# A change to a kernel

A Trainium2 kernel in Tile. Each change is traced through the code before it is run; then its result is given, and at the end why.

## The inputs

From the reference program:

~~~python
D_MODEL = 1024
BATCH = 1
SEQ = 1024
DEPTH = 2
GRID_W = 64
CTX_LEN = 256
N_EVEN = (DEPTH + 1) // 2
N_ODD = DEPTH // 2
EPS = 1e-6
CHUNK = 64
HA = 8
DKA = 64
DVA = 64
WA = HA * DVA
HB = 8
PB = 64
D_INNER = HB * PB
N_GROUPS = 2
D_STATE = 128
CONV_W = 5
XBC_DIM = D_INNER + 2 * N_GROUPS * D_STATE
REC_SPLITS = (HA * DKA, HA * DKA, HA * DKA, WA, WA, D_INNER, D_INNER, N_GROUPS * D_STATE, N_GROUPS * D_STATE, HB, HB)
IN_COLS = 3 * HA * DKA + 2 * WA + 2 * D_INNER + 2 * N_GROUPS * D_STATE + 2 * HB
H_C = 8
NOPE = 128
ROPE = 64
VH = 128
Q_LORA = 384
KV_LORA = 256
ROPE_THETA = 10000.0
Q_BLOCK = 128
ATTN_SCALE = 1.0 / math.sqrt(NOPE + ROPE)
N_EXPERTS = 16
EXPERT_FF = 1024
CAP_FACTOR = 2
kernel_name = 'hybrid_hgrn2_ssd_mla_ecmoe_diffusion'
~~~

The reference program's inputs, by name, type and shape:

~~~text
x: float32 [1, 1024, 1024]
c: float32 [1, 1024]
ctx: float32 [1, 256, 1024]
c_ctx: float32 [1024]
w_mod: float32 [2, 1024, 6144]
b_mod: float32 [2, 6144]
norm_mix: float32 [2, 1024]
norm_ffn: float32 [2, 1024]
norm_out: float32 [1024]
w_in: float32 [1, 1024, 4112]
w_out_rec: float32 [1, 1024, 1024]
conv_w: float32 [1, 5, 1024]
conv_b: float32 [1, 1024]
lb_gamma: float32 [2, 2, 512]
dt_bias: float32 [1, 2, 8]
a_log: float32 [1, 2, 8]
d_skip: float32 [1, 8]
hgrn_norm: float32 [1, 512]
mamba_norm: float32 [1, 512]
w_dq: float32 [1, 1024, 384]
q_norm: float32 [1, 384]
w_uq: float32 [1, 384, 1536]
w_dkv: float32 [1, 1024, 256]
kv_norm: float32 [1, 256]
w_ukv: float32 [1, 256, 2048]
w_kr: float32 [1, 1024, 64]
w_o: float32 [1, 1024, 1024]
w_router: float32 [2, 1024, 16]
w_gate: float32 [2, 16, 1024, 1024]
w_up: float32 [2, 16, 1024, 1024]
w_down: float32 [2, 16, 1024, 1024]
~~~

## The kernel

This version passes the check below. Parts that the changes do not touch are left out, as marked.

~~~python
import math
from contextlib import ExitStack
import numpy as np
import concourse.bass as bass
import concourse.tile as tile
from concourse import mybir
from concourse.masks import make_identity
F32 = mybir.dt.float32
F32R = mybir.dt.float32r
I32 = mybir.dt.int32
U32 = mybir.dt.uint32
U8 = mybir.dt.uint8
BF16 = mybir.dt.bfloat16
AF = mybir.ActivationFunctionType
OP = mybir.AluOpType
AX = mybir.AxisListType
PSUM = bass.MemoryType.PSUM
D = 1024
KT = 8
TC = 256
TL = 1024
T = TC + TL
NT = T // 128
# ... lines 24 to 29 stand in the diff
        self.scratch = scratch
    def bcast_rows(self, ap_row, n, parts=128):
        return bass.AP(tensor=ap_row.tensor, offset=ap_row.offset, ap=[[0, parts], [1, n]])
    def mm3(self, out, a, b, first, last, skip=False):
        mm = self.nc.tensor.matmul
        mm(out, a[0], b[0], start=first, stop=False, skip_group_check=skip)
        mm(out, a[0], b[1], start=False, stop=False, skip_group_check=skip)
        mm(out, a[1], b[0], start=False, stop=last, skip_group_check=skip)
# ... lines 38 to 40 left out
    def rstd(self, pool, ss, n, width):
        nc = self.nc
        v = pool.tile([128, n], F32, name="rs_v", bufs=3)
        nc.vector.tensor_scalar(v, ss, 1.0 / width, EPS, op0=OP.mult, op1=OP.add)
        r = pool.tile([128, n], F32, name="rs_r", bufs=3)
        nc.gpsimd.tensor_tensor(r, v, self.mhalf[:, :n], op=OP.pow)
        return r
    def constants(self):
        nc, io = self.nc, self.io
        c = self.c = self.ctx.enter_context(self.tc.tile_pool(name="consts", bufs=1))
        self.ident = c.tile([128, 128], F32, name="ident")
        make_identity(nc, self.ident)
        self.mhalf = c.tile([128, 32], F32, name="mhalf")
        nc.vector.memset(self.mhalf, -0.5)
# ... lines 55 to 68 left out
        nc, io = self.nc, self.io
# ... lines 70 to 90 left out
        nc, io = self.nc, self.io
# ... lines 92 to 106 left out
    def gla_constants(self, pool):
        nc, io = self.nc, self.io
# ... lines 109 to 117 left out
        self.zero = pool.tile([128, 32], F32, name="zero")
# ... lines 119 to 123 left out
        nc, io = self.nc, self.io
# ... lines 125 to 135 left out
    def mod_round(self, l, r, pool, psum, ptag, wtile=None, column=False):
        nc, io = self.nc, self.io
        ps = psum.tile([128, 512], F32, name="mod", tag=ptag)
        small = dict(tag="wraw", bufs=2) if pool is self.wp else dict(bufs=1)
        bm = pool.tile([128, 512], F32, name="bm", **small)
        b = io["b_mod"]
        nc.gpsimd.dma_start(bm, bass.AP(tensor=b.tensor, offset=b.offset + l * 6 * D + 2048 * r,
                                        ap=[[512, 4], [0, 32], [1, 512]]))
        for k in range(KT):
            w = wtile() if wtile else pool.tile([128, 2048], F32, name="wm", bufs=3)
            nc.sync.dma_start(w, io["w_mod"][l, 128 * k:128 * k + 128, 2048 * r:2048 * r + 2048])
# ... lines 147 to 158 stand in the diff
            src = p.rearrange("p (c j r) -> p j c r", c=4, r=32)
            dst = self.modT[l].rearrange("p (v i j c) -> p v i j c", v=2, i=2, c=4)
            for i in range(2):
                for v in range(2):
                    nc.vector.tensor_copy(dst[:, v, i], src[:, 2 * v:2 * v + 2, :, i])
                nc.vector.scalar_tensor_tensor(self.G[l][:, i, :], self.modT[l][:, 16 + 8 * i:24 + 8 * i], 1.0,
                                               self.gnT[:, 8 * l:8 * l + 8], op0=OP.add, op1=OP.mult)
    def a_transposed(self, l, groups, load, pool, psum, ahi, alo, ptag="tp", base=0):
        nc = self.nc
        for i, tiles in groups:
            xs = []
            n = len(tiles)
            ss = pool.tile([128, n], F32, name="ss", bufs=2)
            for j, t in enumerate(tiles):
# ... lines 173 to 175 left out
                nc.scalar.activation(junk, x, AF.Square, accum_out=ss[:, j:j + 1])
                xs.append(x)
            r = self.rstd(pool, ss, n, D)
            for j in range(n):
                nc.vector.tensor_scalar(xs[j], xs[j], r[:, j:j + 1], None, op0=OP.mult)
            for k in range(KT):
# ... lines 182 to 187 left out
                nc.vector.tensor_scalar(a[:, :w], p[:, :w], self.G[l][:, i, k:k + 1],
                                        self.modT[l][:, 8 * i + k:8 * i + k + 1], op0=OP.mult, op1=OP.add)
                self.split(ahi[:, k, o], alo[:, k, o], a[:, :w])
    def first_input(self, pool, psum, wp, wtile):
        nc = self.nc
        raw = pool.tile([128, KT, T], F32, name="xnt")
        groups = ((1, [0, 1]), (0, [2, 3, 4, 5]), (0, [6, 7, 8, 9]))
        for i, tiles in groups:
            n = len(tiles)
            o = slice(128 * tiles[0], 128 * tiles[0] + 128 * n)
            xs = []
            ss = pool.tile([128, n], F32, name="ss", bufs=2)
            for j, t in enumerate(tiles):
# ... lines 201 to 203 left out
                nc.scalar.activation(junk, x, AF.Square, accum_out=ss[:, j:j + 1])
                xs.append(x)
            r = self.rstd(pool, ss, n, D)
            for j in range(n):
                nc.vector.tensor_scalar(xs[j], xs[j], r[:, j:j + 1], None, op0=OP.mult)
            for k in range(KT):
                p = psum.tile([128, 512], F32, name="tp", tag="tp", bufs=2)
# ... lines 211 to 217 stand in the diff
                nc.vector.tensor_scalar(raw[:, k, o], raw[:, k, o], self.G[0][:, i, k:k + 1],
                                        self.modT[0][:, 8 * i + k:8 * i + k + 1], op0=OP.mult, op1=OP.add)
                self.split(self.ahi[:, k, o], self.alo[:, k, o], raw[:, k, o])
# ... lines 221 to 224 left out
    def wslot(self, wp, n, dt=F32R):
        return wp.tile([128, n], dt, name="w", tag="w", bufs=4)
    def token_major(self, kind, half, wp, psum):
        nc = self.nc
        w_in = self.io["w_in"][0].rearrange("(k p) n -> p k n", p=128)
        j = "igz".index(kind)
        col = 1536 + 512 * j + 256 * half
        hi = self.wslot(wp, KT * 256).rearrange("p (k n) -> p k n", n=256)
        lo = self.wslot(wp, KT * 256).rearrange("p (k n) -> p k n", n=256)
        for q in range(4):
            raw = wp.tile([128, 2, 256], F32, name="wraw", bufs=2)
            ks = slice(2 * q, 2 * q + 2)
            nc.sync.dma_start(raw, w_in[:, ks, col:col + 256])
            self.split(hi[:, ks, :], lo[:, ks, :], raw)
        for t in range(NT):
            ps = psum.tile([128, 512], F32, name="mm", tag="mm")
            o = slice(128 * t, 128 * t + 128)
# ... lines 242 to 247 stand in the diff
                nc.vector.tensor_mul(tm, ps[:, :256], tm)
            nc.gpsimd.dma_start(self.igz[2 * half:2 * half + 2, :, t, 128 * j:128 * j + 128]
                                .rearrange("c p n -> p c n"), tm.rearrange("p (c n) -> p c n", c=2))
    def raw_steps(self, wp, psum):
        nc = self.nc
        w = self.wslot(wp, 2 * KT * 16).rearrange("p (j k n) -> p j k n", j=2, n=16)
        raw = wp.tile([128, KT, 16], F32, name="draw", tag="wraw", bufs=2)
        nc.sync.dma_start(raw, self.io["w_in"][0].rearrange("(k p) n -> p k n", p=128)[:, :, 4096:4112])
        self.split(w[:, 0], w[:, 1], raw)
        ps = psum.tile([128, 512], F32, name="mm", tag="mm")
        for t in range(NT):
            o = slice(128 * t, 128 * t + 128)
# ... lines 260 to 265 stand in the diff
        n16 = [128, NT, 16]
        dt = self.dt
        tmp = self.slot("sp").rearrange("p (j t h) -> p j t h", t=NT, h=16)
        w = lambda name: tmp[:, ("sp_u", "sp_w", "sp_d", "sp_l", "sp_r").index(name)]
        nc.vector.tensor_add(dt, dt, self.dtb[:, None, :].to_broadcast(n16))
# ... lines 271 to 273 left out
        nc.vector.tensor_scalar(w1, u, 1.0, None, op0=OP.add)
# ... lines 275 to 280 left out
        nc.vector.scalar_tensor_tensor(l, d, 0.0, l, op0=OP.is_gt, op1=OP.mult)
        nc.vector.scalar_tensor_tensor(d, d, 0.0, u, op0=OP.is_equal, op1=OP.mult)
        nc.vector.tensor_add(l, l, d)
        nc.vector.scalar_tensor_tensor(dt, dt, 0.0, l, op0=OP.max, op1=OP.add)
# ... lines 285 to 287 left out
        nc.vector.scalar_tensor_tensor(self.la, dt, -1.0, self.alog[:, None, :].to_broadcast(n16),
                                       op0=OP.mult, op1=OP.mult)
        nc.vector.tensor_scalar(self.lndt, dt, 1e-37, None, op0=OP.max)
        nc.scalar.activation(self.lndt, self.lndt, AF.Ln)
        self.dt2 = pool.tile([128, NT, 8], F32, name="dt2")
        nc.vector.tensor_add(self.dt2, dt[:, :, 0:8], dt[:, :, 8:16])
        ps = psum.tile([128, 2, 512], F32, name="sA", tag="sA")[:, 0]
        for j, m in enumerate((self.le, self.ge, self.gt, self.lt, self.ones, self.ones)):
            nc.tensor.matmul(ps[:, 80 * j:80 * j + 80].rearrange("p (t h) -> p t h", h=8), m,
                             self.la[:, :, 8 * (j % 2):8 * (j % 2) + 8], start=True, stop=True)
        self.ex = pool.tile([128, 3, 2, NT, 8], F32, name="ex")
        nc.scalar.activation(self.ex.rearrange("p a d t h -> p (a d t h)"), ps[:, :480], AF.Exp)
        for d in range(2):
            nc.vector.tensor_mul(self.ex[:, 1, d], self.ex[:, 1, d], dt[:, :, 8 * d:8 * d + 8])
    def project_t(self, wp, psum, col, evac):
        nc = self.nc
        w_in = self.io["w_in"][0].rearrange("(k p) n -> p k n", p=128)
        w = self.wslot(wp, 2 * KT * 128).rearrange("p (j k n) -> p j k n", j=2, n=128)
        hi, lo = w[:, 0], w[:, 1]
        for q in range(2):
            raw = wp.tile([128, 4, 128], F32, name="craw", tag="wraw", bufs=2)
            ks = slice(4 * q, 4 * q + 4)
            nc.sync.dma_start(raw, w_in[:, ks, col:col + 128])
            self.split(hi[:, ks, :], lo[:, ks, :], raw)
        for o, n in GROUPS:
            ps = psum.tile([128, 512], F32, name="mm", tag="mm")
# ... lines 314 to 324 stand in the diff
            nc.vector.memset(u[:, lo_:hi_], 0.0)
# ... lines 326 to 332 stand in the diff
            s = o if o == 0 else o + 4
            nc.vector.tensor_scalar(y, u[:, s:s + n], w(0), None, op0=OP.mult)
# ... lines 335 to 348 stand in the diff
            p = psum.tile([128, 512], F32, name="tp", tag="tp")
            o = slice(128 * b, 128 * b + 128)
            for j, src in enumerate((*xt, bt)):
# ... lines 352 to 359 stand in the diff
        x_of = lambda b: xtok[b // 5][:, b % 5, :]
        hs = slice(4 * g, 4 * g + 4)
        h64 = lambda ap: ap.rearrange("p (h v) -> p h v", v=64)
        head = lambda ap: ap[:, :, None].to_broadcast([128, 4, 64])
        two = lambda: psum.tile([128, 2, 512], F32, name="sA", tag="sA")
        def gained(d, b, p):
            xw = work.tile([128, 256], F32, name="xw", bufs=2)
            nc.vector.tensor_mul(h64(xw), h64(x_of(b)), head(self.ex[:, 1, d, b, hs]))
            nc.tensor.matmul(p, btok[:, b, :], xw, start=True, stop=True)
        def update(d, b, s_in, s_out, p):
            if s_in is None:
# ... lines 371 to 374 left out
        sb_of = lambda b: sb[b // 5][:, b % 5, :]
        order = [1, 0] + list(range(9, 1, -1))
        for j0 in range(0, NT - 1, 3):
# ... lines 378 to 388 stand in the diff
            nc.tensor.matmul(pc, bt[:, o], ct[:, o], start=True, stop=True)
            cb = work.tile([128, 128], F32, name="cb", bufs=2)
            nc.vector.tensor_mul(cb, pc, self.offd)
            dg = work.tile([128, 1], F32, name="dg", bufs=2)
            jk = work.tile([128, 128], F32, name="jk", tag="L", bufs=4)
            nc.vector.scalar_tensor_tensor(jk, pc, 1.0, self.ident, op0=OP.mult, op1=OP.mult, accum_out=dg)
# ... lines 395 to 400 stand in the diff
                    nc.scalar.activation(L, lm, AF.Copy, scale=self.la[:, b, q:q + 1])
                    nc.vector.scalar_tensor_tensor(L, self.ident, self.lndt[:, b, q:q + 1], L, op0=OP.mult, op1=OP.add)
                    nc.tensor.matmul(pd[:, 128 * h:128 * h + 128], L, wm, start=(d == 0), stop=(d == 1))
# ... lines 404 to 417 stand in the diff
            for d in range(2):
                if st[d] is not None:
                    nc.tensor.matmul(p[:, 0, 256 * d:256 * d + 256], ct[:, o], st[d], start=True, stop=True)
            if b < NT - 1:
# ... lines 422 to 425 left out
            if b < NT - 1:
# ... lines 427 to 430 left out
            nc.vector.tensor_mul(h64(y), h64(x_of(b)), head(co))
            nc.vector.tensor_add(y, y, py)
            for d in range(2):
                if st[d] is not None:
# ... lines 435 to 439 left out
            else:
# ... lines 441 to 443 left out
                nc.sync.dma_start(z.rearrange("p (c n) -> p c n", n=128),
                                  self.igz[:, :, b, 256:384].rearrange("c p n -> p c n"))
                nc.vector.tensor_mul(yf[:, :256], yf[:, :256], z[:, :256])
                nc.vector.tensor_mul(yf[:, 256:], y, z[:, 256:])
                ss = work.tile([128, 1], F32, name="yss", bufs=2)
                nc.scalar.activation(z, yf, AF.Square, accum_out=ss)
# ... lines 450 to 469 stand in the diff
        res = []
        for d, k in enumerate(ks):
            lb = lambda j: self.lb[:, j, 4 * d + c:4 * d + c + 1]
            b = self.slot(f"b{d}")
            nc.scalar.activation(b, k, AF.Ln, scale=lb(1), bias=lb(0))
            nc.vector.tensor_scalar(k, k, lb(2), lb(1), op0=OP.mult, op1=OP.add)
            if d == 0:
                nc.vector.tensor_tensor_scan(b, self.reset, b, 0.0, op0=OP.mult, op1=OP.add)
                ref, last = 32, 63
            else:
                nc.vector.tensor_tensor_scan(b[:, ::-1], self.reset, b[:, ::-1], 0.0, op0=OP.mult, op1=OP.add)
                ref, last = 31, 0
            ga = work.tile([128, 3, 20], F32, name=f"ga{d}", bufs=2)
            br = work.tile([128, 20], F32, name="br", bufs=2)
            nc.vector.tensor_copy(br, b[:, ref:T:64])
            nc.vector.tensor_sub(ga[:, 0], b[:, last:T:64], br)
            nc.vector.tensor_copy(ga[:, 1], b[:, last:T:64])
            nc.vector.tensor_copy(ga[:, 2], br)
            nc.scalar.activation(ga, ga, AF.Exp)
            nc.vector.tensor_sub(c64(b), c64(b), br[:, :, None].to_broadcast([128, 20, 64]))
            for o, n in GROUPS:
                e = work.tile([128, 512], F32, name="e", bufs=2)
                nc.scalar.activation(e[:, :n], b[:, o:o + n], AF.Exp, scale=-1.0)
                nc.vector.tensor_mul(k[:, o:o + n], k[:, o:o + n], e[:, :n])
            nc.scalar.activation(b, b, AF.Exp)
# ... lines 495 to 514 stand in the diff
                ro = slice(64 * (n % 2), 64 * (n % 2) + 64)
                for h in range(2):
# ... lines 517 to 524 stand in the diff
                    s2 = work.tile([128, 64], F32, name=f"vs{d}", bufs=2)
                    nc.vector.scalar_tensor_tensor(s2, s, ga[:, 1, n:n + 1], w, op0=OP.mult, op1=OP.add)
# ... lines 527 to 539 stand in the diff
                lo_ = slice(128 * blk + 64 * (j // 2), 128 * blk + 64 * (j // 2) + 32)
                hi_ = slice(lo_.start + 32, lo_.start + 64)
                both = slice(lo_.start, hi_.stop)
# ... lines 543 to 545 left out
                    parts = ((32, 32, 0, hi_), (0, 32, 1, lo_), (96, 32, 1, hi_), (64, 32, None, lo_))
                so = slice(128 * blk + 32 * j, 128 * blk + 32 * j + 32)
                for h in range(2):
# ... lines 549 to 567 stand in the diff
                ops = []
                for half in range(2):
                    n = 2 * blk + half
# ... lines 571 to 601 stand in the diff
        return t
    def out_weights(self, pool, w):
# ... lines 604 to 610 left out
    def mod_rows(self, l, i, pool):
# ... lines 612 to 616 left out
        nc.vector.scalar_tensor_tensor(g, g, 1.0, nf, op0=OP.add, op1=OP.mult)
        return m2, g, sh
    def residual(self, l, rows, o, x_src, x_dst, h_dst, pool):
# ... lines 620 to 628 left out
        ss = pool.tile([128, 1], F32, name="rss", bufs=2)
        nc.scalar.activation(h, xm, AF.Square, accum_out=ss)
# ... lines 631 to 638 left out
        for half in range(2):
# ... lines 640 to 700 left out
    def experts(self, l, routes, hs, xs, m5s, ring, pool, psum):
        nc, io = self.nc, self.io
# ... lines 703 to 709 left out
        def prep(e):
            xg = pool.tile([128, D], F32, name="xg", bufs=2)
            gather(hs[0], routes[0][0][:, e:e + 1], xg)
            xt = [pool.tile([128, KT, 128], F32R, name=f"xt{j}", bufs=2) for j in range(2)]
# ... lines 714 to 730 left out
        def gate_up(e, half, q, x, acc, cg):
            xt, xct = x
# ... lines 733 to 817 left out
    def tail(self, l, w_out, fetch, streams):
        tc, nc, io = self.tc, self.nc, self.io
        with tc.tile_pool(name=f"m{l}c", bufs=1, reuse_waits="tile") as mc, \
                tc.tile_pool(name=f"m{l}r", bufs=1, reuse_waits="tile") as ring:
            aff = [mc.tile([NE, n], F32, name=f"aff{n}") for n in (TL, TC)[:len(streams)]]
            with tc.tile_pool(name=f"m{l}m", bufs=1, reuse_waits="tile") as pool, \
                    tc.tile_pool(name=f"m{l}p", bufs=1, space=PSUM, reuse_waits="tile") as psum:
# ... lines 825 to 847 left out
            with tc.tile_pool(name=f"m{l}x", bufs=1, reuse_waits="tile") as pool, \
                    tc.tile_pool(name=f"m{l}q", bufs=1, space=PSUM, reuse_waits="tile") as psum:
# ... lines 850 to 863 left out
        for half in range(2):
# ... lines 865 to 878 left out
    def rope(self, pool, out, x, cs, n):
# ... lines 880 to 883 left out
        for ax in range(2):
# ... lines 885 to 887 left out
            t1, t2 = t[0][:, :, ax, :], t[1][:, :, ax, :]
# ... lines 889 to 894 left out
    def split_weight(self, pool, name, src, shape, bufs=1, view=None):
        raw = pool.tile(shape, F32, name=name + "r", bufs=bufs)
        dst = raw if view is None else view(raw)
# ... lines 898 to 904 left out
        nc, io = self.nc, self.io
# ... lines 906 to 936 left out
    def latent_tile(self, lat, t, acc, gains, cs, wqr, pool, psum):
# ... lines 938 to 942 left out
        ss = pool.tile([128, 2], F32, name="lss", bufs=2)
# ... lines 944 to 980 left out
    def attention(self, lat, pool, psum):
        nc, io = self.nc, self.io
# ... lines 983 to 987 left out
        for hp in range(4):
# ... lines 989 to 998 left out
            for h in (2 * hp, 2 * hp + 1):
# ... lines 1000 to 1027 left out
                for qp in range(4):
                    pt = [pool.tile([128, NT, 256], F32R, name=f"pt{j}", bufs=2) for j in range(2)]
                    for half in range(2):
                        q = slice(256 * qp + 128 * half, 256 * qp + 128 * half + 128)
                        s = psum.tile([128, 3, 512], F32, name="s", tag="s", bufs=2)
                        for b, o, n in ((0, 0, 512), (1, 512, 512), (2, 1024, 256)):
                            ks = slice(o, o + n)
# ... lines 1035 to 1060 left out
                    o = pool.tile([128, 256], F32, name="oh", bufs=2)
                    nc.scalar.activation(o, p[:, :256], AF.Copy)
                    nc.gpsimd.dma_start(self.od[h, :, 256 * qp:256 * qp + 256], o)
    def layer1(self):
        tc = self.tc
        with tc.tile_pool(name="l1c", bufs=1, reuse_waits="tile") as pc:
# ... lines 1067 to 1070 left out
            with tc.tile_pool(name="l1a", bufs=1, reuse_waits="tile") as pool, \
                    tc.tile_pool(name="l1p", bufs=1, space=PSUM, reuse_waits="tile") as psum:
                self.latents(lat, pool, psum)
            with tc.tile_pool(name="l1h", bufs=1, reuse_waits="tile") as pool, \
                    tc.tile_pool(name="l1s", bufs=1, space=PSUM, reuse_waits="tile") as psum:
                self.attention(lat, pool, psum)
    def final_norm(self):
        nc = self.nc
        with self.tc.tile_pool(name="fin", bufs=1, reuse_waits="tile") as pool:
            g = self.row_const(pool, "no", self.io["norm_out"])
            for t in range(8):
# ... lines 1082 to 1085 left out
                ss = pool.tile([128, 1], F32, name="fss", bufs=4)
# ... lines 1087 to 1110 left out
    def _layer0(self, stop):
        tc, nc = self.tc, self.nc
        self.igz = self.scratch("igz", [4, 128, NT, 384])
        self.y0 = self.scratch("y0", [T, 256])
        self.ocat = self.scratch("ocat", [T, D])
        with tc.tile_pool(name="l0a", bufs=1) as pa, \
                tc.tile_pool(name="l0ps", bufs=1, space=PSUM) as psum:
            class PS:
                def tile(_, shape, dt, name=None, tag=None, bufs=2):
                    return psum.tile(shape, dt, name=name, tag=tag, bufs=2)
            ps = PS()
            self.ahi = pa.tile([128, KT, T], F32R, name="ahi")
            self.alo = pa.tile([128, KT, T], F32R, name="alo")
            self.dt = pa.tile([128, NT, 16], F32, name="dt")
# ... lines 1125 to 1182 stand in the diff
    ang = np.stack([pos // 64, pos % 64], 1).astype(np.float32)[:, :, None] * inv
    return np.concatenate([np.cos(ang).reshape(TL, 32), np.sin(ang).reshape(TL, 32)], 1).astype(np.float32)
_INS = ["x", "c", "ctx", "c_ctx", "w_mod", "b_mod", "norm_mix", "norm_ffn", "norm_out", "w_in", "w_out_rec",
        "conv_w", "conv_b", "lb_gamma", "dt_bias", "a_log", "d_skip", "hgrn_norm", "mamba_norm", "w_dq", "q_norm",
        "w_uq", "w_dkv", "kv_norm", "w_ukv", "w_kr", "w_o", "w_router", "w_gate", "w_up", "w_down"]
def kernel(**inputs):
    import concourse.bacc as _bacc
    from concourse.bass_utils import run_bass_kernel_spmd as _run
    nc = _bacc.Bacc("TRN2", target_bir_lowering=False, num_devices=1)
    arrays, io = {}, {}
    for name in _INS:
        a = np.ascontiguousarray(inputs[name])
        arrays[f"in_{name}"] = a
        io[name] = nc.dram_tensor(f"in_{name}", a.shape, mybir.dt.from_np(a.dtype), kind="ExternalInput").ap()
    arrays["rope"] = rope_table()
    io["rope"] = nc.dram_tensor("rope", (TL, 64), F32, kind="ExternalInput").ap()
    out = nc.dram_tensor("out", (1, TL, D), F32, kind="ExternalOutput").ap()
    with tile.TileContext(nc) as tc:
        Kernel(tc, io, out, lambda name, shape, dt=F32: tc.dram_tile(shape, dt, name=name)).build()
    r = _run(nc, [arrays], core_ids=[0])
    return r.results[0]["out"]
~~~

## The check

Each version is built for the chip and then run in the instruction-level simulator with its race detector on. The run must end, and the outputs must be finite and agree with the reference within bounds. A version can fail by a data race, a semaphore race, a deadlock, NaN or inf, wrong values, a read of memory that it has not written, or a refusal by the build. The simulator fills memory that was never written with NaN and refuses most reads of bytes that still belong to an earlier tile. Tile gives a tile its slot at its first write; tiles of one tag take their slots in the order in which the code first writes them, while other ready work may be reordered; a deadlock over slots is found when the kernel is built.

## Change 1, to the kernel above

~~~diff
--- before.py
+++ after.py
@@ -24,6 +24,30 @@
 EPS = 1e-6
 NE = 16
 GROUPS = ((0, 256), (256, 512), (768, 512))
+class Beside:
+    def __init__(self):
+        self.queue, self.ended = [], set()
+    def add(self, name, gen):
+        self.queue.append((name, gen))
+    def step(self):
+        name, gen = self.queue[0]
+        for us in gen:
+            return us
+        self.queue.pop(0)
+        self.ended.add(name)
+        return 0.0
+    def run(self, us):
+        while us > 0 and self.queue:
+            us -= self.step()
+    def until(self, name):
+        while name not in self.ended:
+            self.step()
+    def drain(self):
+        while self.queue:
+            self.step()
+    def cover(self, chain):
+        for us in chain:
+            self.run(us)
 class Kernel:
     def __init__(self, tc, io, out, scratch):
         self.tc, self.nc, self.io, self.out = tc, tc.nc, io, out
@@ -147,12 +171,14 @@
             for j in range(4):
                 nc.tensor.matmul(ps[32 * j:32 * j + 32, :], self.sT[:, k, :], w[:, 512 * j:512 * j + 512],
                                  start=(k == 0), stop=(k == KT - 1), skip_group_check=True)
+            yield 1.0
         mv = pool.tile([128, 512], F32, name="mv", **small)
         nc.vector.tensor_add(mv, ps, bm)
         for i in range(2):
             dst = self.mods[l, i, 2048 * r:2048 * r + 2048].rearrange("(j f) -> j f", f=512)
             nc.gpsimd.dma_start(dst, mv[i::32, :])
         if column:
+            yield 1.0
             p = psum.tile([128, 512], F32, name="tp", tag="tp", bufs=2)
             for c in range(4):
                 nc.tensor.transpose(p[:, 128 * c:128 * c + 128], mv[:, 128 * c:128 * c + 128], self.ident)
@@ -211,7 +237,8 @@
                 for j in range(n):
                     nc.tensor.transpose(p[:, 128 * j:128 * j + 128], xs[j][:, 128 * k:128 * k + 128], self.ident)
                 nc.scalar.activation(raw[:, k, o], p[:, :128 * n], AF.Copy)
-        self.mod_round(0, 0, pool, psum, "mm", wtile, column=True)
+        for _ in self.mod_round(0, 0, pool, psum, "mm", wtile, column=True):
+            pass
         for i, tiles in groups:
             o = slice(128 * tiles[0], 128 * tiles[0] + 128 * len(tiles))
             for k in range(KT):
@@ -242,6 +269,7 @@
             for k in range(KT):
                 self.mm3(ps[:, :256], (self.ahi[:, k, o], self.alo[:, k, o]), (hi[:, k, :], lo[:, k, :]),
                          k == 0, k == KT - 1)
+                yield 0.33
             tm = wp.tile([128, 256], F32, name="tm", bufs=2)
             nc.scalar.activation(tm, ps[:, :256], AF.Copy if kind == "i" else AF.Sigmoid)
             if kind == "z":
@@ -260,6 +288,7 @@
             for k in range(KT):
                 self.mm3(ps[:, 16 * t:16 * t + 16], (self.ahi[:, k, o], self.alo[:, k, o]),
                          (w[:, 0, k, :], w[:, 1, k, :]), k == 0, k == KT - 1)
+            yield 0.7
         nc.vector.tensor_copy(self.dt.rearrange("p t n -> p (t n)"), ps[:, :16 * NT])
     def step_sizes(self, pool, work, psum):
         nc = self.nc
@@ -314,11 +343,12 @@
             for k in range(KT):
                 self.mm3(ps[:, :n], (hi[:, k, :], lo[:, k, :]),
                          (self.ahi[:, k, o:o + n], self.alo[:, k, o:o + n]), k == 0, k == KT - 1)
+                yield n / 790.0
             evac(o, n, ps[:, :n])
     def slot(self, name, n=T):
         t = self.slots.tile([128, T + 8], F32, name=name, tag="slot", bufs=self.nslots)
         return t[:, :n]
-    def conv_col(self, wp, psum, ct):
+    def conv_col(self, wp, psum, ct, out):
         nc = self.nc
         u = self.slot(f"c{ct}", T + 8)
         for lo_, hi_ in ((0, 2), (258, 262), (1286, 1288)):
@@ -326,7 +356,7 @@
         def evac(o, n, p):
             s = 2 + o if o == 0 else 6 + o
             nc.scalar.activation(u[:, s:s + n], p, AF.Copy)
-        self.project_t(wp, psum, 3072 + 128 * ct, evac)
+        yield from self.project_t(wp, psum, 3072 + 128 * ct, evac)
         w = lambda j: self.colp[:, 8 * j + ct:8 * j + ct + 1]
         for o, n in GROUPS:
             y = self.cwork.tile([128, 512], F32, name="cy", bufs=1)[:, :n]
@@ -335,14 +365,10 @@
             for j in range(1, 5):
                 nc.vector.scalar_tensor_tensor(y, u[:, s + j:s + j + n], w(j), y, op0=OP.mult, op1=OP.add)
             nc.scalar.activation(u[:, o:o + n], y, AF.Silu, bias=self.colp[:, 40 + ct:41 + ct])
-        return u[:, :T]
-    def ssd_columns(self, g, wp, psum):
-        ct = self.conv_col(wp, psum, 6 + g)
-        bt = self.conv_col(wp, psum, 4 + g)
-        return ct, bt, [self.conv_col(wp, psum, 2 * g + j) for j in range(2)]
-    def ssd_turn(self, cols, psum):
-        nc = self.nc
-        ct, bt, xt = cols
+        out[ct] = u[:, :T]
+    def ssd_turn(self, g, cols, out, psum):
+        nc = self.nc
+        ct, bt, xt = cols[6 + g], cols[4 + g], (cols[2 * g], cols[2 * g + 1])
         btok = self.slot("btok").rearrange("p (t n) -> p t n", n=128)
         xtok = [self.slot(f"xtok{j}").rearrange("p (t n) -> p t n", n=256) for j in range(2)]
         for b in range(NT):
@@ -352,8 +378,9 @@
                 nc.tensor.transpose(p[:, 128 * j:128 * j + 128], src[:, o], self.ident)
             nc.scalar.activation(xtok[b // 5][:, b % 5, :], p[:, :256], AF.Copy)
             nc.scalar.activation(btok[:, b, :], p[:, 256:384], AF.Copy)
+            yield 1.0
         sb = [self.slot(f"sb{j}").rearrange("p (t n) -> p t n", n=256) for j in range(2)]
-        return ct, bt, btok, xtok, sb
+        out.extend((ct, bt, btok, xtok, sb))
     def ssd_scan(self, g, cols, work, psum):
         nc = self.nc
         ct, bt, btok, xtok, sb = cols
@@ -378,11 +405,13 @@
             part = [(j, order[j]) for j in range(j0, j0 + 3)]
             p = two()
             ps = (p[:, 0, 0:256], p[:, 0, 256:512], p[:, 1, 0:256])
+            yield 1.0
             for (j, b), q in zip(part, ps):
                 gained(1, b, q)
             for (j, b), q in zip(part, ps):
                 update(1, b, sb_of(b) if j else None, sb_of(order[j + 1]), q)
-        def kernel_of(b):
+            yield 1.0
+        def kernel_of(b, res):
             o = slice(128 * b, 128 * b + 128)
             p = two()
             pd, pc = p[:, 0], p[:, 1, 0:128]
@@ -395,6 +424,8 @@
             co = work.tile([128, 4], F32, name="co", bufs=2)
             nc.vector.scalar_tensor_tensor(co, self.dt2[:, b, hs], dg, self.dsk[:, hs], op0=OP.mult, op1=OP.add)
             for h in range(4):
+                if h % 2 == 0:
+                    yield 1.2
                 for d, (lm, wm) in enumerate(((self.gt, self.le), (self.lt, self.ge))):
                     q = 8 * d + 4 * g + h
                     L = work.tile([128, 128], F32, name="L", bufs=4)
@@ -404,14 +435,16 @@
             m = work.tile([128, 4, 128], F32, name="m", bufs=2)
             nc.scalar.activation(m, pd.rearrange("p (h t) -> p h t", t=128), AF.Exp)
             nc.vector.tensor_mul(m, m, cb[:, None, :].to_broadcast([128, 4, 128]))
-            return m, co
+            res[b] = m, co
         s = None
-        nxt = kernel_of(0)
+        ker = {}
+        yield from kernel_of(0, ker)
         for b in range(NT):
             o = slice(128 * b, 128 * b + 128)
-            m, co = nxt
             if b + 1 < NT:
-                nxt = kernel_of(b + 1)
+                yield from kernel_of(b + 1, ker)
+            yield 1.0
+            m, co = ker.pop(b)
             p = two()
             py, pu = p[:, 1, 0:256], p[:, 1, 256:512]
             st = (s, sb_of(b) if b != 1 else None)
@@ -450,20 +483,20 @@
                 r = self.rstd(work, ss, 1, 512)
                 nc.vector.scalar_tensor_tensor(yf, yf, r, self.mbn, op0=OP.mult, op1=OP.mult)
                 nc.gpsimd.dma_start(self.ocat[o, 512:1024], yf)
-    def gla_columns(self, c, wp, psum):
+    def gla_columns(self, c, wp, psum, work, out):
         nc = self.nc
         q = self.slot("q")
         def evac_q(o, n, p):
             nc.scalar.activation(q[:, o:o + n], p, AF.Sigmoid)
             nc.vector.tensor_mul(q[:, o:o + n], p, q[:, o:o + n])
-        self.project_t(wp, psum, 128 * c, evac_q)
+        yield from self.project_t(wp, psum, 128 * c, evac_q)
         ks = []
         for d in range(2):
             k = self.slot(f"k{d}")
-            self.project_t(wp, psum, 512 * (d + 1) + 128 * c,
-                           lambda o, n, p, k=k: nc.scalar.activation(k[:, o:o + n], p, AF.Sigmoid))
+            yield from self.project_t(wp, psum, 512 * (d + 1) + 128 * c,
+                                      lambda o, n, p, k=k: nc.scalar.activation(k[:, o:o + n], p, AF.Sigmoid))
             ks.append(k)
-        return q, ks
+        out[c] = q, ks
     def gla_gates(self, c, q, ks, work):
         nc = self.nc
         c64 = lambda ap: ap.rearrange("p (n t) -> p n t", t=64)
@@ -495,20 +528,26 @@
             nc.vector.tensor_mul(b, b, q)
             res.append((k, b, ga))
         return res
-    def gla_states(self, d, k, ga, v, work, psum):
-        nc = self.nc
-        ts = self.slot(f"ts{d}").rearrange("p (n t) -> p n t", t=64)
-        order = list(range(20)) if d == 0 else [3, 2, 1, 0] + list(range(19, 3, -1))
-        s = None
-        for j0 in range(0, 20, 8):
-            part = order[j0:min(j0 + 8, 19)]
-            blocks = sorted({n // 2 for n in order[j0:j0 + 8]})
+    def gla_chain(self, c, gates, work, psum):
+        nc = self.nc
+        v = work.tile([128, NT, 128], F32, name="v", bufs=2)
+        nc.sync.dma_start(v, self.igz[c, :, :, 0:128])
+        hgn = work.tile([128, 128], F32, name="hgn", bufs=1)
+        nc.gpsimd.dma_start(hgn, self.bcast_rows(self.io["hgrn_norm"][:, 128 * c:128 * c + 128], 128))
+        ts = [self.slot(f"ts{d}").rearrange("p (n t) -> p n t", t=64) for d in range(2)]
+        order = [list(range(20)), [3, 2, 1, 0] + list(range(19, 3, -1))]
+        state = [None, None]
+        def states(j0, d):
+            k, _, ga = gates[d]
+            part = order[d][j0:min(j0 + 8, 19)]
+            blocks = sorted({n // 2 for n in order[d][j0:j0 + 8]})
+            m = len(blocks)
             pt = psum.tile([128, 512], F32, name="tp", tag="tp")
             for j, blk in enumerate(blocks):
                 nc.tensor.transpose(pt[:, 128 * j:128 * j + 128], k[:, 128 * blk:128 * blk + 128], self.ident)
             kt = work.tile([128, 4, 128], F32, name="kt", bufs=2)
-            m = len(blocks)
             nc.scalar.activation(kt[:, :m, :], pt[:, :128 * m].rearrange("p (t n) -> p t n", n=128), AF.Copy)
+            yield self.cov[0]
             p = psum.tile([128, 2, 512], F32, name="sA", tag="sA")
             at = lambda n: p[:, n % 2, 64 * blocks.index(n // 2):64 * blocks.index(n // 2) + 64]
             for n in part:
@@ -517,8 +556,9 @@
                     ch = slice(64 * h, 64 * h + 64)
                     nc.tensor.matmul(at(n)[ch], kt[ro, blocks.index(n // 2), ch], v[ro, n // 2, ch],
                                      start=True, stop=True)
+            s = state[d]
             for j, n in enumerate(part):
-                nxt = order[j0 + j + 1]
+                nxt = order[d][j0 + j + 1]
                 w = work.tile([128, 64], F32, name="vw", bufs=3)
                 nc.scalar.activation(w, at(n), AF.Copy, scale=ga[:, 0, n:n + 1])
                 if s is not None:
@@ -527,13 +567,9 @@
                     s = s2
                 else:
                     s = w
-                nc.vector.tensor_scalar(ts[:, nxt, :], s, ga[:, 2, nxt:nxt + 1], None, op0=OP.mult)
-        return ts
-    def gla_scan(self, c, res, v, work, psum):
-        nc = self.nc
-        hgn = work.tile([128, 128], F32, name="hgn", bufs=1)
-        nc.gpsimd.dma_start(hgn, self.bcast_rows(self.io["hgrn_norm"][:, 128 * c:128 * c + 128], 128))
-        oh = work.tile([128, NT, 2, 64], F32, name="oh", bufs=1)
+                nc.vector.tensor_scalar(ts[d][:, nxt, :], s, ga[:, 2, nxt:nxt + 1], None, op0=OP.mult)
+            state[d] = s
+            yield self.cov[1]
         def scores(blk):
             p = psum.tile([128, 2, 512], F32, name="sA", tag="sA")
             for j in range(4):
@@ -549,19 +585,44 @@
                     ch = slice(64 * h, 64 * h + 64)
                     for col, n, d, to in parts:
                         nc.tensor.matmul(p[32 * j:32 * j + 32, h, col:col + n],
-                                         self.zero[ch, :] if d is None else res[d][0][ch, so],
-                                         res[d or 0][1][ch, to], start=True, stop=True, skip_group_check=True)
+                                         self.zero[ch, :] if d is None else gates[d][0][ch, so],
+                                         gates[d or 0][1][ch, to], start=True, stop=True, skip_group_check=True)
             am = [work.tile([128, 2, 2, 64], F32, name=f"am{d}", bufs=2 - d) for d in range(2)]
             for d in range(2):
                 nc.vector.tensor_mul(am[d], p[:, :, None, 64 * d:64 * d + 64].to_broadcast([128, 2, 2, 64]),
                                      self.amask[d])
             nc.vector.tensor_add(am[0], am[0], am[1])
             return p, am[0].rearrange("p h c t -> p h (c t)")
+        yield self.cov[2]
+        for j0 in range(0, 20, 8):
+            for d in range(2):
+                yield from states(j0, d)
+        oh = v.rearrange("p t (h v) -> p t h v", v=64)
+        ss = work.tile([128, NT, 2], F32, name="oss", bufs=1)
+        r = work.tile([128, NT, 2], F32, name="ors", bufs=1)
+        dst = self.ocat[:, 128 * c:128 * c + 128].rearrange("(t p) n -> p t n", p=128)
+        def finish(t0, n):
+            t = slice(t0, t0 + n)
+            e = lambda: work.tile([128, 512], F32, name="fe", tag="e", bufs=2)[:, :128 * n]
+            sq = e().rearrange("p (t h v) -> p t h v", h=2, v=64)
+            nc.scalar.activation(sq, oh[:, t], AF.Square)
+            nc.vector.tensor_reduce(ss[:, t], sq, AX.X, OP.add)
+            nc.vector.tensor_scalar(ss[:, t], ss[:, t], 1.0 / 64, EPS, op0=OP.mult, op1=OP.add)
+            nc.gpsimd.tensor_tensor(r[:, t], ss[:, t], self.mhalf[:, :2 * n].rearrange("p (t h) -> p t h", h=2),
+                                    op=OP.pow)
+            g = e().rearrange("p (t n) -> p t n", n=128)
+            nc.sync.dma_start(g, self.igz[c, :, t, 128:256])
+            nc.vector.tensor_mul(g, g, hgn[:, None, :].to_broadcast([128, n, 128]))
+            nc.vector.tensor_mul(oh[:, t], oh[:, t], r[:, t, :, None].to_broadcast([128, n, 2, 64]))
+            nc.vector.tensor_mul(oh[:, t], oh[:, t], g.rearrange("p t (h v) -> p t h v", h=2))
+            nc.gpsimd.dma_start(dst[:, t], oh[:, t].rearrange("p t h v -> p t (h v)"))
         nxt = scores(0)
+        yield self.cov[3]
         for blk in range(NT):
             p, a = nxt
             if blk + 1 < NT:
                 nxt = scores(blk + 1)
+            yield self.cov[4]
             po = p[:, :, 128:192]
             for h in range(2):
                 ch = slice(64 * h, 64 * h + 64)
@@ -571,31 +632,15 @@
                     for d, first in ((0, 0), (1, 3)):
                         if n != first:
                             ops.append((po[64 * half:64 * half + 64, h, :],
-                                        res[d][1][ch, 64 * n:64 * n + 64], res[d][2][ch, n, :]))
+                                        gates[d][1][ch, 64 * n:64 * n + 64], ts[d][ch, n, :]))
                 nc.tensor.matmul(po[:, h, :], a[:, h, :], v[:, blk, ch], start=True, stop=not ops,
                                  skip_group_check=True)
-                for j, (out, l, r) in enumerate(ops):
-                    nc.tensor.matmul(out, l, r, start=False, stop=(j == len(ops) - 1), skip_group_check=True)
+                for j, (out, l, r_) in enumerate(ops):
+                    nc.tensor.matmul(out, l, r_, start=False, stop=(j == len(ops) - 1), skip_group_check=True)
             nc.scalar.activation(oh[:, blk], po, AF.Copy)
-        ss = work.tile([128, NT, 2], F32, name="oss", bufs=1)
-        for t0 in range(0, NT, 4):
-            n = min(4, NT - t0)
-            sq = work.tile([128, 512], F32, name="sq", tag="e", bufs=2)
-            sq = sq.rearrange("p (t h v) -> p t h v", h=2, v=64)[:, :n]
-            nc.scalar.activation(sq, oh[:, t0:t0 + n], AF.Square)
-            nc.vector.tensor_reduce(ss[:, t0:t0 + n], sq, AX.X, OP.add)
-        r = self.rstd(work, ss.rearrange("p t h -> p (t h)"), 20, 64)
-        r = r.rearrange("p (t h) -> p t h", h=2)
-        dst = self.ocat[:, 128 * c:128 * c + 128].rearrange("(t p) n -> p t n", p=128)
-        for t0 in range(0, NT, 4):
-            n = min(4, NT - t0)
-            ts = slice(t0, t0 + n)
-            g = work.tile([128, 512], F32, name="g", tag="e", bufs=2).rearrange("p (t n) -> p t n", n=128)[:, :n]
-            nc.sync.dma_start(g, self.igz[c, :, ts, 128:256])
-            nc.vector.tensor_mul(g, g, hgn[:, None, :].to_broadcast([128, n, 128]))
-            nc.vector.tensor_mul(oh[:, ts], oh[:, ts], r[:, ts, :, None].to_broadcast([128, n, 2, 64]))
-            nc.vector.tensor_mul(oh[:, ts], oh[:, ts], g.rearrange("p t (h v) -> p t h v", h=2))
-            nc.gpsimd.dma_start(dst[:, ts], oh[:, ts].rearrange("p t h v -> p t (h v)"))
+            yield self.cov[5]
+            if blk in (3, 7, 9):
+                finish(blk // 4 * 4, blk % 4 + 1)
     def row_const(self, pool, name, src, bufs=1, parts=128):
         t = pool.tile([parts, D], F32, name=name, bufs=bufs)
         self.nc.sync.dma_start(t, self.bcast_rows(src, D, parts))
@@ -1125,58 +1170,65 @@
             with tc.tile_pool(name="l0w", bufs=1) as wp:
                 self.wp = wp
                 wtile = lambda: self.wslot(wp, 2048, F32)
-                with tc.tile_pool(name="l0b", bufs=1) as pb:
+                with tc.tile_pool(name="l0b", bufs=1, reuse_waits="tile") as pb:
                     self.mod_inputs(pb, ps)
                     self.first_input(pb, ps, wp, wtile)
                 with tc.tile_pool(name="l0c", bufs=1, reuse_waits="tile") as pc, \
-                        tc.tile_pool(name="l0s", bufs=1, reuse_waits="tile") as self.slots:
+                        tc.tile_pool(name="l0s", bufs=1, reuse_waits="tile") as self.slots, \
+                        tc.manual_schedule(engines={mybir.EngineType.PE}):
                     self.nslots = 11
-                    tm = lambda kind, half: self.token_major(kind, half, wp, ps)
+                    self.cov = (1.0, 2.5, 2.0, 1.6, 1.6, 1.2)
+                    side = Beside()
+                    tm = lambda kind, half: side.add(f"{kind}{half}", self.token_major(kind, half, wp, ps))
+                    rnd = lambda l, r: side.add(f"m{l}{r}", self.mod_round(l, r, wp, ps, "mm", wtile,
+                                                                          column=(l == 1 and r == 0)))
                     self.layer0_constants(pc, ps)
-                    def beside(filler, chain):
-                        p0 = tc.tile_snap_priority()
-                        f = filler()
-                        with tc.high_priority(offset=tc.tile_snap_priority() - p0):
-                            chain()
-                        return f
                     with tc.tile_pool(name="l0ssd", bufs=1, reuse_waits="tile") as work:
                         self.cwork = work
                         self.ssd_constants(work)
-                        self.raw_steps(wp, ps)
-                        c0 = self.ssd_columns(0, wp, ps)
+                        cols = {}
+                        side.add("dt", self.raw_steps(wp, ps))
+                        for ct in (0, 1, 4, 6):
+                            side.add(f"c{ct}", self.conv_col(wp, ps, ct, cols))
+                        side.until("c6")
                         self.step_sizes(work, work, ps)
-                        t0 = self.ssd_turn(c0, ps)
-                        def next_group():
-                            c = self.ssd_columns(1, wp, ps)
-                            tm("z", 0)
-                            tm("z", 1)
-                            return c
-                        c1 = beside(next_group, lambda: self.ssd_scan(0, t0, work, ps))
-                        t1 = self.ssd_turn(c1, ps)
-                        def first_pair():
-                            c = self.gla_columns(0, wp, ps)
-                            tm("i", 0)
-                            return c
-                        cols = beside(first_pair, lambda: self.ssd_scan(1, t1, work, ps))
+                        for ct in (7, 5, 2, 3):
+                            side.add(f"c{ct}", self.conv_col(wp, ps, ct, cols))
+                        tm("z", 0)
+                        tm("z", 1)
+                        turned = []
+                        side.run(4.0)
+                        side.cover(self.ssd_turn(0, cols, turned, ps))
+                        side.cover(self.ssd_scan(0, turned, work, ps))
+                        side.until("c3")
+                        tm("i", 0)
+                        gcols = {}
+                        turned = []
+                        side.run(4.0)
+                        side.cover(self.ssd_turn(1, cols, turned, ps))
+                        side.until("z1")
+                        side.add("q0", self.gla_columns(0, wp, ps, work, gcols))
+                        side.cover(self.ssd_scan(1, turned, work, ps))
+                        side.until("q0")
+                        side.until("i0")
                     with tc.tile_pool(name="l0gla", bufs=1, reuse_waits="tile") as work:
                         self.gla_constants(work)
+                        gates = {0: self.gla_gates(0, *gcols[0], work)}
+                        def columns(c):
+                            yield from self.gla_columns(c, wp, ps, work, gcols)
+                            gates[c] = self.gla_gates(c, *gcols[c], work)
                         rounds = (((0, 1),), ((0, 2),), ((1, 0),), ((1, 1), (1, 2)))
                         for c in range(4):
-                            gates = self.gla_gates(c, *cols, work)
-                            v = work.tile([128, NT, 128], F32, name="v", bufs=1)
-                            nc.sync.dma_start(v, self.igz[c, :, :, 0:128])
-                            def filler():
-                                cols = self.gla_columns(c + 1, wp, ps) if c < 3 else None
-                                if c < 3:
-                                    tm("gig"[c], (0, 1, 1)[c])
-                                for l, r in rounds[c]:
-                                    self.mod_round(l, r, wp, ps, "mm", wtile, column=(l == 1 and r == 0))
-                                return cols
-                            def chain():
-                                res = [(k, b, self.gla_states(d, k, ga, v, work, ps))
-                                       for d, (k, b, ga) in enumerate(gates)]
-                                self.gla_scan(c, res, v, work, ps)
-                            cols = beside(filler, chain)
+                            if c < 3:
+                                side.add(f"q{c + 1}", columns(c + 1))
+                                tm("gig"[c], (0, 1, 1)[c])
+                            for lr in rounds[c]:
+                                rnd(*lr)
+                            side.cover(self.gla_chain(c, gates.pop(c), work, ps))
+                            if c < 3:
+                                side.until(f"q{c + 1}")
+                                side.until("gig"[c] + str((0, 1, 1)[c]))
+                        side.drain()
 def rope_table():
     pos = np.arange(TL)
     inv = (np.float32(10000.0) ** (-np.arange(16, dtype=np.float32) / np.float32(16))).astype(np.float32)
~~~

### Trace

1. The diff, in order.
 - `Beside`: a FIFO of generators. `run(us)` steps the head until the budget is spent, and `cover` steps one chain and calls `run` at each of its yields.
 - `mod_round`, `token_major`, `raw_steps`, `project_t`, `conv_col`: become generators, using tags "mm", "tp", "w", "wraw".
 - `first_input`: drains `mod_round` in place.
 - `ssd_turn`, `ssd_scan`, `kernel_of`: yields added; results go through `out` and `ker`.
 - `gla_columns`: results go to `out[c]`.
 - `gla_states` and `gla_scan` merge into `gla_chain`: `v` bufs 2, `oh` a view of `v`, new `ors`, and `finish` called at blocks 3, 7, 9.
 - `_layer0`: PE manual schedule, the queue of side work, pool `l0b` with `reuse_waits`.

2. PSUM slots. Can an interleaved order hold more than two tiles of a tag? "mm" belongs only to side work, and `step` touches only `self.queue[0]`, so one is live, with the next begun after evacuation. "tp" tiles are filled and evacuated with no yield between in `ssd_turn`, in `states` and in the `column` part of `mod_round`. "sA" in `gla_chain`: `p` of blk and `nxt` of blk+1, which is two. In `ssd_scan`, `kernel_of` reads its `p` for the last time before the main `p = two()`. No excess here.

3. Slots of tag "slot", 11 of them. During turn 0: c0, c1, c4, c6 (4), btok and xtok0/1 (3), side columns at most c7, c5, c2, c3 (4): at most 11. In scan 0, c0 and c1 are finished and sb0/1 take their place: 7 + 4 = 11. In turn 1: 4 + 3; in scan 1, 7 plus q, k0, k1 = 10. In the GLA part, for c: q is finished after the gates, leaving k0, b0, k1, b1 and ts0, ts1 (6); the side adds q, k0, k1, b0, b1 (5): 11. The count fits exactly.

4. Does `oh` over `v` destroy anything still wanted? All `states` calls precede `scores(0)`, so they read `v` first. At blk, the matmul reads `v[:, blk, ch]`, then `nc.scalar.activation(oh[:, blk], po, AF.Copy)` overwrites that block only. Later blocks read `v[:, blk+1]` and beyond. Tile tracks the write after read. `ga0`/`ga1` have bufs 2: chain c and the gates of c+1. The aliasing is sound.

5. DRAM scratch `igz`, the z part. Scan 1 reads `self.igz[:, :, b, 256:384]`. `side.until("z1")` precedes `side.cover(self.ssd_scan(1, ...))`, and z0 is ahead in the FIFO. The i part for c = 0: `side.until("i0")` precedes the chain that loads `v`. Both are closed by those `until` calls.

6. The g part. `finish` issues `nc.sync.dma_start(g, self.igz[c, :, t, 128:256])`. Who writes columns 128:256 of `igz[0]`? Only `token_major("g", 0)`: j = 1, so `128 * j` = 128, rows 0:2. It is added by `tm("gig"[c], (0, 1, 1)[c])` at c = 0, after `side.add("q1", columns(c + 1))`. The `until` for "g0" stands after `side.cover(self.gla_chain(0, ...))`. The old `beside` called `filler()` before `chain()`, so the g writes came earlier in program order; now only the budgets decide. Are they enough?

7. Queue at chain 0's start: q1, g0, m01 (everything earlier was emptied by `until("q0")`, and i0 stood before q0). Cost of q1: three `project_t`, each 8 yields of 256/790 = 0.324 and 16 of 512/790 = 0.648, so 12.96 each, 38.9 in all. Budget before `finish(0, 4)`: 2.0 + 6·(1.0 + 2.5) + 1.6 + 4·(1.6 + 1.2) = 35.8. Each `run` may overshoot by part of a step, so the trips are counted out.

8. First projection.
 - 2.0 takes 7 small steps.
 - 1.0 takes 1 small and 2 big (14 big left).
 - 2.5 takes 4 (10 left), 1.0 takes 2 (8), 2.5 takes 4 (4), 1.0 takes 2 (2).
 - 2.5 takes the last 2 big and 4 small of the second projection.

 Second projection.
 - 1.0 takes its other 4 small.
 - 2.5 takes 4 big (12 left), then 2 (10), 4 (6), 2 (4), 4 (0).

 The six `states` calls end there with the second projection's steps used up.

9. Third projection: cov[3] = 1.6 takes 5 small. Block 0: 3 small and 1 big (15 left), then 2 (13). Block 1: 3 and 2 (8). Block 2: 3 and 2 (3). Block 3: 1.6 takes the last 3; then 1.2 begins with the exhausted generator, which emits the evacuation and `gates[1]` at cost 0.0, pops q1, and gives g0 four steps of 0.33. Those are k = 0..3 of t = 0. Its evacuation and its `dma_start` into `igz` come only after k = 7.

10. The chain then resumes with `if blk in (3, 7, 9)` and calls `finish(0, 4)`, which loads `igz[0, :, 0:4, 128:256]`. At that point of the program no instruction has written any of these bytes. Tile derives dependencies from what has been traced, so this read waits on nothing that fills it; the later g0 store becomes a write after read and is ordered behind it. So it is not a race: the stale read is fixed in the order.

11. Do the later calls fare better? Blocks 4 to 7 each give 5 + 4 steps: 36 more, 40 in all, so t = 0..3 have been stored and `finish(4, 4)` wants t = 4..7. Blocks 8 and 9 bring 58 steps, so t up to 6, and `finish(8, 2)` wants 8 and 9. All three are unwritten. For c = 1, g0 is complete through its `until`; for c = 2, g1 again stands behind q3 with the same budgets, so the same happens.

12. Effect: `g` receives never-written DRAM, which the simulator fills with NaN. `nc.vector.tensor_mul(g, g, hgn...)` and the product into `oh` carry it to `ocat`.

13. Weighing: PSUM tags, slots, `v` aliasing and the z and i parts close. The g read before its write is certain, since the emission order is fixed when the code is traced, and does not depend on the schedule. The forecast is a read of memory that was never written, first at chain 0's `finish(0, 4)`; the same event could also be reported as NaN.

Verdict before the run: it reads memory that it has not written, or goes out of bounds (chance of passing: 4 in 100).

### Result

The version produced NaN or inf.

~~~text
NonfiniteError: igz_82 has 65536 nan elements, 100%
~~~

## Trying a fix

Steps 6 and 10 found it: the 65536 NaN elements of `igz_82` are the 128 × 4 × 128 g block that `finish(0, 4)` loads. The stores of "g0" and "g1" must be emitted before chains 0 and 2 load them; queueing them ahead of the columns keeps the cover.

~~~diff
--- before.py
+++ after.py
@@ -1221,6 +1221,6 @@
                         for c in range(4):
                             if c < 3:
+                                tm("gig"[c], (0, 1, 1)[c])
                                 side.add(f"q{c + 1}", columns(c + 1))
-                                tm("gig"[c], (0, 1, 1)[c])
                             for lr in rounds[c]:
                                 rnd(*lr)
~~~

Chain 0 gives at least 35.8 before `finish(0, 4)`; g0 costs 26.4. In chain 2 the leftover m02 adds 8, making 34.4, still inside, and only t = 0..3 is wanted there. `finish(8, 2)` comes after 52.6. The columns now end through `until` after each chain, so live slots do not exceed 11. The changed PE order could expose a slot deadlock, and later faults may have been hidden; both look unlikely. Chance of passing: 87 in 100.

The patched version passed the check.

The run confirms that all g loads now follow their stores; it was not run on a chip. The patch cures the order, but by budgets alone: a smaller `self.cov` could bring the fault back, and a `side.until` before `finish` would remove that. It gives up emitting `gates[1]` inside chain 0, and likewise `gates[2]` and `gates[3]` inside chains 1 and 2. The swap of "i1" and "q2" at c = 1 adds order this fault did not need, untested alone.

## Why change 1 failed

A dependency is derived only from accesses already traced, so a load emitted before its store has nothing to wait for; this follows from the code's order and from the check's rule on unwritten memory. Before the change, `f = filler()` ahead of `chain()` protected the load. A chip would be harmed too: `g` would hold whatever the scratch contained and would multiply `oh` (not run).

The trace in hindsight. The forecast was right about the mechanism; the verdict named a read of unwritten memory, while the run classed it as NaN, a report that step 13 allowed for. Steps 6 to 10 decided it, and their trip counts hold on recount. One false step: step 2, `"mm" belongs only to side work`; `first_input` also drains `mod_round` on "mm", before the queue exists, which is harmless. Step 12's path to `ocat` was not reached by the failing run, since its message stops at the scratch. Step 11 does not mention m02, which still heads the queue at chain 2 and only delays g1 further. The patched pass does not test step 3's count of 11 in the GLA part, since the next gates are now emitted after each chain; the failing version did get through the build, where a deadlock over slots is found.

To carry over. When emission order is handed to a budgeted queue of generators, check for each read in the covered chain of bytes that a queued generator writes that those writes are emitted first: by an `until`, or by a count of the budgets where there is none.
